# A change to a kernel

A Trainium2 kernel in raw Bass. Each change is traced through the code before it is run; then its result is given, and at the end why.

## The inputs

From the reference program:

~~~python
D_MODEL = 1024
BATCH = 1
SEQ = 512
DEPTH = 2
HEAD_DIM = 64
N_HEADS_A = 6
DILATED_PATTERNS = ((128, 1), (512, 4), (2048, 16))
N_HEADS_B = 6
Q_LORA_RANK = 384
KV_LORA_RANK = 256
QK_NOPE_DIM = 64
QK_ROPE_DIM = 32
V_HEAD_DIM = 64
ROPE_BASE = 10000.0
MLA_Q_BLOCK = 128
N_HEADS_C = 4
GRID_W = 64
NA_ROWS = 8
NA_COLS = 16
NA_COL_BLOCK = 16
NA_COL_SPAN = 32
WIDTH_A = N_HEADS_A * HEAD_DIM
WIDTH_B = N_HEADS_B * V_HEAD_DIM
WIDTH_C = N_HEADS_C * HEAD_DIM
MIX_WIDTH = WIDTH_A + WIDTH_B + WIDTH_C
SPLIT_SIZES = (WIDTH_A, WIDTH_A, WIDTH_A, Q_LORA_RANK, KV_LORA_RANK, QK_ROPE_DIM, WIDTH_C, WIDTH_C, WIDTH_C)
IN_COLS = sum(SPLIT_SIZES)
D_FF = 2816
N_EXPERTS = 8
TOP_K = 2
D_FF_EXPERT = 3584
MOE_BLOCK = 128
RMS_EPS = 1e-6
NEG_INF = -1e30
kernel_name = "hybrid_dilated_mla_neighbourhood_moe_encoder"
_drawn_inputs = setup_inputs
def setup_inputs(seed: int = 0) -> dict:
    key = jax.random.key(seed)
    ks = jax.random.split(key, 24)
    f32 = jnp.float32
    n_dense = (DEPTH + 1) // 2
    n_moe = DEPTH // 2
    res = (2 * DEPTH) ** -0.5
    def normal(k, shape, fan_in, gain=1.0):
        return jax.random.normal(k, shape, f32) * (gain * fan_in ** -0.5)
    def norm_gain(k, shape):
        return 1.0 + 0.02 * jax.random.normal(k, shape, f32)
    return {
        "x": jax.random.normal(ks[0], (BATCH, SEQ, D_MODEL), f32),
        "g_mix": norm_gain(ks[1], (DEPTH, D_MODEL)),
        "w_in": normal(ks[2], (DEPTH, D_MODEL, IN_COLS), D_MODEL),
        "g_q": norm_gain(ks[3], (DEPTH, Q_LORA_RANK)),
        "g_kv": norm_gain(ks[4], (DEPTH, KV_LORA_RANK)),
        "w_uq": normal(ks[5], (DEPTH, Q_LORA_RANK, N_HEADS_B * (QK_NOPE_DIM + QK_ROPE_DIM)), Q_LORA_RANK),
        "w_ukv": normal(ks[6], (DEPTH, KV_LORA_RANK, N_HEADS_B * (QK_NOPE_DIM + V_HEAD_DIM)), KV_LORA_RANK),
        "rpb": 0.1 * jax.random.normal(ks[7], (DEPTH, N_HEADS_C, 2 * NA_ROWS - 1, 2 * NA_COLS - 1), f32),
        "g_out_a": norm_gain(ks[8], (DEPTH, WIDTH_A)),
        "g_out_b": norm_gain(ks[9], (DEPTH, WIDTH_B)),
        "g_out_c": norm_gain(ks[10], (DEPTH, WIDTH_C)),
        "w_o": normal(ks[11], (DEPTH, MIX_WIDTH, D_MODEL), MIX_WIDTH, res),
        "g_ffn": norm_gain(ks[12], (DEPTH, D_MODEL)),
        "w1": normal(ks[13], (n_dense, D_MODEL, D_FF), D_MODEL),
        "w3": normal(ks[14], (n_dense, D_MODEL, D_FF), D_MODEL),
        "w2": normal(ks[15], (n_dense, D_FF, D_MODEL), D_FF, res),
        "w_router": normal(ks[16], (n_moe, D_MODEL, N_EXPERTS), D_MODEL),
        "e_w1": normal(ks[17], (n_moe, N_EXPERTS, D_MODEL, D_FF_EXPERT), D_MODEL),
        "e_w3": normal(ks[18], (n_moe, N_EXPERTS, D_MODEL, D_FF_EXPERT), D_MODEL),
        "e_w2": normal(ks[19], (n_moe, N_EXPERTS, D_FF_EXPERT, D_MODEL), D_FF_EXPERT, res),
        "g_final": norm_gain(ks[20], (D_MODEL,)),
    }
def setup_inputs(seed=0):
    import zlib
    import numpy as np
    out = dict(_drawn_inputs(seed))
    spreads = {}
    factors = {'g_q': 5.59,
     'g_kv': 3.313,
     'g_out_a': 4.992,
     'g_out_b': 4.04,
     'g_out_c': 5.026,
     'g_ffn': 3.173,
     'g_final': 2.965}
    for name, (base, spread) in spreads.items():
        noise = np.random.default_rng([zlib.crc32(name.encode()), seed]).standard_normal(out[name].shape)
        drawn = base * np.exp(spread * noise) if base else spread * noise
        out[name] = __import__('jax').numpy.asarray(drawn.astype(out[name].dtype))
    for name, factor in factors.items():
        out[name] = (out[name] * factor).astype(out[name].dtype)
    return out
~~~

## The kernel

This version passes the check below. Parts that the changes do not touch are left out, as marked.

~~~python
from contextlib import ExitStack
import concourse.bass as bass
from concourse import mybir
F32 = mybir.dt.float32
F32R = mybir.dt.float32r
U32 = mybir.dt.uint32
I32 = mybir.dt.int32
ALU = mybir.AluOpType
ACT = mybir.ActivationFunctionType
AX = mybir.AxisListType
P = 128
SEQ, D, LAYERS = 512, 1024, 2
NT = SEQ // P
ND = D // P
HD = 64
HA, HB, HC = 6, 6, 4
NH = HA + HB + HC
RQ, RKV, ROPE = 384, 256, 32
QKB = HD + ROPE
WA, WB, WC = HA * HD, HB * HD, HC * HD
IN_COLS = 3 * WA + RQ + RKV + ROPE + 3 * WC
COL_QA, COL_KA, COL_VA = 0, WA, 2 * WA
COL_B = 3 * WA
COL_QC = COL_B + RQ + RKV + ROPE
COL_KC, COL_VC = COL_QC + WC, COL_QC + 2 * WC
DB = RQ + RKV + ROPE
DFF = 2816
NE, DFE = 8, 3584
GRID, NAR, NAC = 64, 8, 16
EPS = 1e-6
NEG = -1e30
STRIP = 2 * SEQ - P
UNIT = 2 * P
NU = (2 * SEQ) // UNIT + NE - 1
PADW = 128
RING = 6144
T_ID = 0
T_EPS = T_ID + P
T_COS = T_EPS + 1
T_SIN = T_COS + NT * HB * 16
T_DIST = T_SIN + NT * HB * 16
T_AMASK = T_DIST + STRIP
T_CMASK = T_AMASK + STRIP
T_TRI = T_CMASK + GRID
T_ONES = T_TRI + P
T_UNIT = T_ONES + P
T_E = T_UNIT + NU * NE
T_W = T_E + NE
PAIRS = [("A", 0), ("A", 1), ("A", 2), ("B", 0), ("B", 1), ("B", 2), ("C", 0), ("C", 1)]
STEPS = NH * NT
FT = DFF // P
FE = DFE // P
ARENA = 25472
ROWS = 2 * D
FC = 4
CHUNKS = FE // FC
SLOTS = 7
SLOT = ND * FC * P
PARTS = 3 * CHUNKS
EHS = 4
GIVEN_GU, GIVEN_FREE, GIVEN_Y, GIVEN_TURN = FE, 4, 4, 2
Y_TURNS = {2: (0, 1), 4: (2, 3)}
CLASSES = [128, 132, 136, 140, 144, 148, 152, 156, 160, 168, 176, 184, 192, 208, 224, 256]
HIGH = -(1 << 12)
WS = 3
VS = 3
GROUPS = [(0, WA), (WA, WA + WB), (WA + WB, D)]
CH = DFF // UNIT
SLOPES = [2.0 ** (-8.0 * (h + 1) / HA) for h in range(HA)]
QSCALE = {"A": HD ** -0.5, "B": QKB ** -0.5, "C": HD ** -0.5}
ROT = 6
# ... lines 72 to 93 left out
def second_norm_jobs(l):
    j = []
    for t in range(NT + 2):
        j += [(("op", t, 1), "D")] if t < NT else []
        j += [(("h2", t - 1, i), "AD"[i]) for i in range(2)] if 1 <= t <= NT else []
        j += [(("lg", t - 2), "D")] if t >= 2 and l == LAYERS - 1 else []
    return j
def prep_jobs(p):
    if PAIRS[p][0] == "B":
        return [(("qk", p, w, i), "AD"[w]) for i in range(2) for w in range(2)]
    return [(("qk", p, w), "AD"[w]) for w in range(2)]
def prep_at(p, k):
    js = prep_jobs(p)
    at = [1, 2, 3, 4] if len(js) == 4 else [1, 3]
    return [js[at.index(k)]] if k in at else []
def dense_jobs():
    j = [((m, f), "AD"[m == "u"]) for f in range(FT) for m in ("g", "u")]
    j += [(("d", i, t), "D") for i in range(2) for t in range(NT)]
    return j
def moe_front_jobs():
    return [(("lt",), "D"), (("rk",), "D")]
def split_order():
    order = [("w", 0), ("w", 1), ("x", 0), ("w", 2), ("x", 1), ("x", 2), ("x", 3)]
    order += [("w", j) for j in range(WS, 2 * FT)] + [("h", 0), ("v", 0), ("v", 1)]
    for f in range(1, FT):
        order += [("h", f), ("v", f + 1)]
    return order + [("v", n) for n in range(FT + 1, 2 * FT)]
SPLITS = split_order()
def split_of(kind, j):
    return SPLITS.index((kind, j))
class Jobs:
    def __init__(self):
        self.at, self.who, self.nth, self.count = {}, [], [], {"A": 0, "D": 0, "X": 0}
# ... lines 127 to 137 left out
    def bank(self, *name):
        return self.at[name] % ROT
    def filled(self, *name):
        return self.at[name] + 1
    def emptied(self, *name):
        return self.nth[self.at[name]]
def trunk(nc, a):
    J = Jobs()
    ctx = ExitStack()
    with ctx:
        def sb(name, cols, dt=F32, rows=P):
            return ctx.enter_context(nc.sbuf_tensor(name, [rows, cols], dt))
        def sem(name):
            return ctx.enter_context(nc.semaphore(name))
        ps = ctx.enter_context(nc.psum_tensor("ps", [P, 8, 512], F32))
# ... lines 153 to 155 left out
        ring = sb("weight_ring", 2 * RING)
        gains = sb("gains", 3 * D + RQ + RKV)
        tab = sb("tables", T_W)
        small = sb("small", 256)
        A0_at = nc.sbuf_base
        A0 = sb("attention_arena", ARENA)
        off = [0]
        def part(n):
            s = off[0]
            off[0] += n
            assert off[0] <= ARENA, off[0]
            return A0[:, s:s + n]
# ... lines 168 to 182 left out
        on = lat[:, 0:NT * D].rearrange("p (t d) -> p t d", t=NT)
# ... lines 184 to 212 left out
        at = (FT + 22) * SEQ
# ... lines 214 to 216 left out
        rms = small[:, 12:24]
        rr = small[:, 24:36]
        mx = small[:, 36:40]
        nmx = small[:, 40:44]
        ls = small[:, 44:52].rearrange("p (b t) -> p b t", b=2)
        rl = small[:, 52:60].rearrange("p (b t) -> p b t", b=2)
        slot_at = [ring[:, SLOT * i:SLOT * (i + 1)] for i in range(3)] \
            + [A0[:, 4 * D + SLOT * i:4 * D + SLOT * (i + 1)] for i in range(SLOTS - 3)]
        gate_up = [v.rearrange("p (k c) -> p k c", k=ND) for v in slot_at]
        down = [v.rearrange("p (f c) -> p f c", f=FC) for v in slot_at]
        rows = A0[:, 0:ROWS].rearrange("p (b d) -> p b d", b=2)
        yrow = A0[:, ROWS:2 * ROWS].rearrange("p (b d) -> p b d", b=2)
        at = 4 * D + (SLOTS - 3) * SLOT
        yT = A0[:, at:at + ND * UNIT].rearrange("p (k s) -> p k s", k=ND)
        at += ND * UNIT
        eh = A0[:, at:at + EHS * UNIT].rearrange("p (f s) -> p f s", f=EHS)
        at += EHS * UNIT
        esil = A0[:, at:at + 2 * UNIT].rearrange("p (b s) -> p b s", b=2)
        at += 2 * UNIT
        logitT = A0[0:NE, at:at + SEQ]
        assert at + SEQ <= ARENA
        h4 = on
        XT = hT[:, 0:ND * UNIT].rearrange("p (k s) -> p k s", k=ND)
        back = A0[:, 0:8 * D].rearrange("p (n d) -> p n d", n=2 * NT)
        used = [0]
        def rt(*shape):
            n = 1
            for d in shape:
                n *= d
            v = gains[:, 2 * D + used[0]:2 * D + used[0] + n]
            used[0] += n
            return v.rearrange("p (a b) -> p a b", a=shape[0]) if len(shape) == 2 else v
        logit, top, lot0, lot1, both = (rt(NT, NE) for _ in range(5))
        pick = rt(NT * NE).bitcast(U32).rearrange("p (t e) -> p t e", t=NT)
        rank, hit = rt(NT, NE), rt(NT, NE)
        pickf, slotf = rt(NT, 2), rt(NT, 2)
        gap, eg, den, g0, g1 = (rt(NT) for _ in range(5))
        tile_cnt = rt(NT, NE)
        cnt, more, units, incl, excl, first, tot = (rt(NE) for _ in range(7))
        past, owns, left = rt(NU, NE), rt(NU, NE), rt(NU, NE)
        planf = rt(3 * NU + 2)
        plan = rt(3 * NU + 2).bitcast(I32)
        slot = rt(NT * 2).bitcast(U32)
        wr = rt(ND * NE).rearrange("p (k e) -> p k e", k=ND)
        rows_dram = nc.dram_tensor("rows_by_slot", [(NU + 2) * UNIT, D], F32).ap()
        y_dram = nc.dram_tensor("results_by_slot", [(NU + 1) * UNIT, D], F32).ap()
        pad_dram = nc.dram_tensor("padded_bias", [GRID, LAYERS * HC * 15, PADW], F32).ap()
        loaded = [sem("ring_loaded_0"), sem("ring_loaded_1")]
# ... lines 265 to 269 left out
        filled = sem("banks_filled")
        emptied = {"A": sem("banks_emptied_by_act"), "D": sem("banks_emptied_by_dve"), "X": sem("exponentials_done")}
# ... lines 272 to 276 left out
        pv_done = sem("head_steps_accumulated")
# ... lines 278 to 285 left out
        filled_before, router_in = sem("rows_filled_before_scatter"), sem("router_loaded")
        gates_sub, gates_exp, lots_ready = sem("gate_gap_ready"), sem("gate_exp_done"), sem("lots_ready")
        slots_ready, plan_ready, scattered = sem("slots_ready"), sem("plan_ready"), sem("rows_scattered")
        rows_in, slot_in = sem("unit_rows_loaded"), [sem(f"slot_loaded_{i}") for i in range(SLOTS)]
        turned, turn_out = sem("unit_turns_filled"), sem("unit_turns_emptied")
        gu_filled, e_silu, gu_free = sem("gate_up_filled"), sem("expert_silu_done"), sem("gate_up_banks_given")
        dn_done, y_out, y_stored = sem("down_steps_done"), sem("unit_results_emptied"), sem("results_stored")
        w2_used = sem("slices_of_w2_used")
        gathered = [sem(f"results_gathered_{t}") for t in range(NT)]
        final_gain, idle_set = sem("final_gain_loaded"), sem("idle_rows_set")
        entries = []
        def wsrc(ap, c0, n):
            return ap[:, c0:c0 + n].rearrange("(k p) c -> p k c", p=P)
        def entry(key, loads, last):
            entries.append((key, loads, last))
        for l in range(LAYERS):
# ... lines 302 to 322 left out
        n_of = {e[0]: n for n, e in enumerate(entries)}
# ... lines 324 to 328 left out
        def wview(key, i=0):
            n = n_of[key]
            o, k, c, _ = entries[n][1][i]
            s = (n % 2) * RING + o
            return ring[:, s:s + k * c].rearrange("p (k c) -> p k c", k=k)
        def layer_gains(l):
            return [(g_mix, a["g_mix"][l]), (g_ffn, a["g_ffn"][l]),
                    (g_out[:, 0:WA], a["g_out_a"][l]), (g_out[:, WA:WA + WB], a["g_out_b"][l]),
                    (g_out[:, WA + WB:], a["g_out_c"][l]), (g_q, a["g_q"][l]), (g_kv, a["g_kv"][l])]
        NG = 7
        block = ctx.enter_context(nc.Block())
        def parts_free(engine, kind, j):
            if kind == "w" and j >= WS:
                engine.wait_ge(filled, J.filled(0, "gu"[(j - WS) % 2], (j - WS) // 2))
            elif kind == "v" and j < VS:
                engine.wait_ge(filled, J.filled(0, "u", FT - 2 if j < 2 else FT - 1))
            elif kind == "v" and j - VS == FT - 1:
                engine.wait_ge(filled, J.filled(0, "d", 0, NT - 1))
            elif kind == "v":
                engine.wait_ge(w2_used, j - VS + 1 - (j - VS >= FT))
        @block.sync
        def _(sp):
            sp.dma_start(x3[:, 0, :], a["x"][0, 0:P, :]).then_inc(x_in[0], 16)
            sp.dma_start(tab[:, 0:T_COS], a["tables"][:, 0:T_COS]).then_inc(ident_in, 16)
            sp.dma_start(g_mix, a["g_mix"][0].partition_broadcast(P)).then_inc(mix_in, 16)
            sp.dma_start(x3[:, 1, :], a["x"][0, P:2 * P, :]).then_inc(x_in[1], 16)
            for n, (key, loads, last) in enumerate(entries):
                if n >= 2:
                    last_use = entries[n - 2][2]
                    if last_use[0] == "split":
                        sp.wait_ge(low_made, split_of(*last_use[1:]) + 1)
                    else:
                        sp.wait_ge(filled, J.filled(*last_use))
                for (o, k, c, src) in loads:
                    s = (n % 2) * RING + o
                    sp.dma_start(ring[:, s:s + k * c].rearrange("p (k c) -> p k c", k=k), src)\
                        .then_inc(loaded[n % 2], 16)
                if n == 0:
                    for t in range(2, NT):
                        sp.dma_start(x3[:, t, :], a["x"][0, t * P:(t + 1) * P, :]).then_inc(x_in[t], 16)
                    sp.dma_start(tab[:, T_COS:], a["tables"][:, T_COS:]).then_inc(tab_in, 16)
            sp.wait_ge(router_in, 16)
            L = LAYERS - 1
            sp.wait_ge(filled, J.filled(L, "h2", NT - 1, 1))
            def load_part(e, p):
                c, m = divmod(p, 3)
                if m < 2:
                    src = a[("e_w1", "e_w3")[m]][0][e][:, c * FC * P:(c + 1) * FC * P].rearrange("(k p) c -> p k c", p=P)
                    sp.dma_start(gate_up[p % SLOTS], src).then_inc(slot_in[p % SLOTS], 16)
                else:
                    src = a["e_w2"][0][e][c * FC * P:(c + 1) * FC * P, :].rearrange("(f p) c -> p f c", p=P)
                    sp.dma_start(down[p % SLOTS], src).then_inc(slot_in[p % SLOTS], 16)
            def slot_used(u, p):
                c, m = divmod(p, 3)
                sp.wait_ge(dn_done if m == 2 else gu_filled, u * FE + (c * FC + FC + GIVEN_GU))
            for p in range(SLOTS):
                load_part(0, p)
            sp.wait_ge(plan_ready, 1)
            n_units = sp.value_load(plan[0:1, 2 * NU:2 * NU + 1], min_val=1, max_val=NU)
            with sp.Fori(0, NU) as u:
                with sp.If(u < n_units):
                    e = sp.value_load(plan[0:1, bass.ds(u, 1)], min_val=0, max_val=NE - 1)
                    nxt = sp.value_load(plan[0:1, bass.ds(u + 2 * NU + 1, 1)], min_val=0, max_val=NE - 1)
                    for p in range(SLOTS, PARTS):
# ... lines 393 to 399 left out
                with sp.Else():
                    sp.dma_start(y_dram[bass.ds(u * UNIT + UNIT, UNIT), :], a["x"][0][0:UNIT, :]).then_inc(idle_set, 16)
            for t in range(NT):
                sp.wait_ge(fin_ready, t + 1)
                sp.dma_start(a["out"][0][t * P:(t + 1) * P, :], x3[:, t, :]).then_inc(out_done, 16)
            sp.wait_ge(out_done, 16 * NT)
        @block.gpsimd
        def _(pool):
# ... lines 408 to 416 left out
            pool.dma_start(pad_dram.rearrange("c r w -> r c w"),
                           padt.unsqueeze(1).to_broadcast([LAYERS * HC * 15, GRID, PADW])).then_inc(pad_out, 16)
            pool.wait_ge(pad_out, 16)
            halves = 0
            for l in range(LAYERS):
                for n in range(HA + HC):
                    if l and n == 0:
                        pool.wait_ge(filled, J.filled(0, "d", 1, NT - 1))
                    if l or n >= 2:
                        m = l * (HA + HC) + n - 2
# ... lines 427 to 437 left out
                    else:
# ... lines 439 to 447 left out
                        cm = tab[:, T_CMASK:T_CMASK + GRID].unsqueeze(1).to_broadcast([P, 14, GRID])
                        nc.gpsimd.tensor_tensor(b3, b3, cm, ALU.add).then_inc(strip_ready, 1)
                if l == 0:
                    for i in range((NU + 1) * UNIT // SEQ):
                        pool.dma_start(rows_dram[UNIT + i * SEQ:UNIT + (i + 1) * SEQ, :], a["x"][0]).then_inc(filled_before, 16)
                    pool.wait_ge(gains_free, 1)
                    for dst, src in layer_gains(1):
                        pool.dma_start(dst, src.partition_broadcast(P)).then_inc(gains_in, 16)
            pool.wait_ge(y_ready, LAYERS * NT)
            pool.dma_start(wr, a["w_router"][0].rearrange("(k p) e -> p k e", p=P)).then_inc(router_in, 16)
            pool.dma_start(g_mix, a["g_final"].partition_broadcast(P)).then_inc(final_gain, 16)
            pool.wait_ge(filled_before, 16 * ((NU + 1) * UNIT // SEQ))
            pool.wait_ge(h_ready, 2 * LAYERS * NT)
            pool.wait_ge(slots_ready, 1)
            for t in range(NT):
                for j in range(2):
                    pool.indirect_dma_start(rows_dram, bass.IndirectOffsetOnAxis(ap=slot[:, 2 * t + j:2 * t + j + 1], axis=0),
                                            h4[:, t, :], None).then_inc(scattered, 16)
            pool.wait_ge(plan_ready, 1)
            n_units = pool.value_load(plan[0:1, 2 * NU:2 * NU + 1], min_val=1, max_val=NU)
            pool.wait_ge(scattered, 16 * 2 * NT)
            pool.dma_start(rows, rows_dram[UNIT:2 * UNIT, :].rearrange("(b p) d -> p b d", p=P)).then_inc(rows_in, 16)
            with pool.Fori(0, NU) as u:
                with pool.If(u < n_units):
                    pool.wait_ge(turned, u * 8 + 4)
                    pool.dma_start(rows, rows_dram[bass.ds(u * UNIT + 2 * UNIT, UNIT), :]
                                   .rearrange("(b p) d -> p b d", p=P)).then_inc(rows_in, 16)
            pool.wait_ge(y_stored, n_units * 16 + 32)
            pool.sem_inc(idle_set, 16)
# ... lines 477 to 485 left out
        def _(pe):
            pe.wait_ge(ident_in, 16)
            def take(*name):
                n = J.at[name]
                if n >= ROT:
                    pe.wait_ge(emptied[J.who[n - ROT]], J.nth[n - ROT])
                return ps[:, n % ROT, :]
            def arrived(key):
                n = n_of[key]
                pe.wait_ge(loaded[n % 2], full_at[n])
            def emptied_upto(*name):
                pe.wait_ge(emptied[J.who[J.at[name]]], J.emptied(*name))
            def turn(job, srcs):
                b = take(*job)
                for i, s in enumerate(srcs):
                    w = s.shape[1]
                    last = nc.tensor.transpose(b[0:w, i * P:(i + 1) * P], s, ident)
                last.then_inc(filled, 1)
            def rows_times(job, lhsT, w, kt, t, c0, n):
                b = take(*job)
                for k in range(kt):
                    last = nc.tensor.matmul(b[:, 0:n], lhsT[:, k, t * P:(t + 1) * P], w[:, k, c0:c0 + n],
                                            start=(k == 0), stop=(k == kt - 1))
                last.then_inc(filled, 1)
            def cols_times(job, w, c0):
                b = take(*job)
                for k in range(ND):
                    last = nc.tensor.matmul(b[:, :], w[:, k, c0:c0 + P], hT3[:, k, :],
                                            start=(k == 0), stop=(k == ND - 1))
                last.then_inc(filled, 1)
            def parts_made(n):
                pe.wait_ge(low_made, n + 1)
                pe.wait_ge(high_made, n + 1)
            def norm_turn(l, name, t):
                rows = h4 if name == "h2" else mixed
                pe.wait_ge(h_ready, (2 * l + (name == "h2")) * NT + t + 1)
                for i in range(2):
                    turn((l, name, t, i), [rows[:, t, (4 * i + k) * P:(4 * i + k + 1) * P] for k in range(4)])
            def turned_rows_stored(l, name, t):
                emptied_upto(l, name, t, 0)
                emptied_upto(l, name, t, 1)
            def prep(l, name):
                p, w = name[1], name[2]
                kind, pp = PAIRS[p]
                if kind == "B":
                    h = 2 * pp + name[3]
                    src = kvn4 if w else qn4
                    turn((l,) + name, [src[:, t, h, 0:QKB] for t in range(NT)])
                    return
                key = (l, "qk" + kind)
                arrived(key)
                cols_times((l,) + name, wview(key), (WA if kind == "A" else WC) * w + P * pp)
            def logits(t):
                turned_rows_stored(LAYERS - 1, "h2", t)
                b = take(LAYERS - 1, "lg", t)
                for k in range(ND):
                    last = nc.tensor.matmul(b[0:NE, 0:P], wr[:, k, :], hT3[:, k, t * P:(t + 1) * P],
                                            start=(k == 0), stop=(k == ND - 1))
                last.then_inc(filled, 1)
            for l in range(LAYERS):
# ... lines 546 to 574 left out
                def scores(g):
                    h, t = divmod(g, NT)
                    p, i = divmod(h, 2)
                    kind = PAIRS[p][0]
                    rows = QKB if kind == "B" else HD
                    if t == 0:
                        for name, _ in prep_jobs(p):
                            emptied_upto(l, *name)
                    b = take(l, "S", g)
                    nc.tensor.matmul(b[:, :], qk5[0:rows, p % 2, 0, i, t * P:(t + 1) * P],
                                     qk5[0:rows, p % 2, 1, i, :], start=True, stop=True).then_inc(filled, 1)
# ... lines 586 to 638 left out
                if l == 0:
                    for j in range(2 * FT):
                        b = take(l, "gu"[j % 2], j // 2)
                        parts_made(max(split_of("w", j), split_of("x", NT - 1)))
                        for k in range(ND):
                            for w, xx in ((1, xh3), (0, xl3), (0, xh3)):
                                last = nc.tensor.matmul(b, w5[:, j % WS, w, k, :], xx[:, k, :],
                                                        start=(k == 0 and w == 1), stop=(k == ND - 1 and xx is xh3 and w == 0))
                        last.then_inc(filled, 1)
                    for i in range(2):
                        banks = []
                        def product(f, t):
                            v = v_parts[(i * FT + f) % VS]
                            parts = ((hl3[f], 0), (hh3[:, f, :], 1), (hh3[:, f, :], 0))
                            for n, (h, j) in enumerate(parts):
                                last = nc.tensor.matmul(banks[t], h[:, t * P:(t + 1) * P], v[:, j, :],
                                                        start=(f == 0 and n == 0), stop=(f == FT - 1 and n == 2))
                            return last
                        behind = VS if i else 0
                        for f in range(FT - behind):
                            parts_made(max(split_of("v", i * FT + f), split_of("h", f)))
                            for t in range(NT):
# ... lines 661 to 663 left out
                                if f == FT - 1:
                                    last.then_inc(filled, 1)
                                elif t == NT - 1:
                                    last.then_inc(w2_used, 1)
                        if behind:
                            parts_made(len(SPLITS) - 1)
                            for t in range(NT):
                                for f in range(FT - behind, FT):
                                    last = product(f, t)
                                last.then_inc(filled, 1)
            pe.sem_inc(gu_filled, GIVEN_GU)
            pe.sem_inc(dn_done, GIVEN_GU)
# ... lines 676 to 678 left out
            for t in range(NT):
                last = nc.tensor.transpose(b[:, t * NE:(t + 1) * NE], logitT[:, t * P:(t + 1) * P], ident[0:NE, 0:NE])
            last.then_inc(filled, 1)
            pe.wait_ge(lots_ready, 1)
            b = take(l, "rk")
            every = both.rearrange("p t e -> p (t e)")
            nc.tensor.matmul(b[:, 0:NT * NE], tri, every, start=True, stop=True)
            nc.tensor.matmul(b[:, P:P + NT * NE], ones, every, start=True, stop=True).then_inc(filled, 1)
            pe.wait_ge(plan_ready, 1)
            pe.wait_ge(emptied["D"], J.emptied(l, "rk"))
            n_units = pe.value_load(plan[0:1, 2 * NU:2 * NU + 1], min_val=1, max_val=NU)
            def rows_turned(i):
                for k in range(2):
                    for r in range(2):
                        last = nc.tensor.transpose(ps[:, 6 + i % 2, (2 * k + r) * P:(2 * k + r + 1) * P],
                                                   rows[:, r, (2 * i + k) * P:(2 * i + k + 1) * P], ident)
                last.then_inc(turned, 1)
            def next_rows_turned(u, i):
                pe.wait_ge(rows_in, u * 16 + 32)
                pe.wait_ge(turn_out, u * 8 + (4 + i + 3 + GIVEN_TURN))
                rows_turned(i)
            def results_turned(u, i):
                pe.wait_ge(y_out, u * 4 + GIVEN_Y)
                pe.wait_ge(turn_out, u * 8 + (i + 3 + GIVEN_TURN))
                for r in range(2):
                    for k in range(2):
                        last = nc.tensor.transpose(ps[:, 6 + i % 2, (2 * r + k) * P:(2 * r + k + 1) * P],
                                                   yT[:, 2 * i + k, r * P:(r + 1) * P], ident)
                last.then_inc(turned, 1)
            def part_in(u, p):
                pe.wait_ge(slot_in[p % SLOTS], (u * (PARTS // SLOTS) + (p // SLOTS + 1)) * 16)
            def gate_up_step(u, f, n):
                c, i = divmod(f, FC)
                pe.wait_ge(gu_free, u * FE + (f - 1 + GIVEN_FREE))
                for m in range(2):
                    if i == 0:
                        part_in(u, 3 * c + m)
                    w = gate_up[(3 * c + m) % SLOTS]
                    for k in range(ND):
                        last = nc.tensor.matmul(ps[:, f % 2, m * UNIT:m * UNIT + n], w[:, k, i * P:(i + 1) * P],
                                                XT[:, k, 0:n], start=(k == 0), stop=(k == ND - 1))
                last.then_inc(gu_filled, 1)
            def down_step(u, f, n):
                c, i = divmod(f, FC)
                if i == 0:
                    part_in(u, 3 * c + 2)
                if f == 0:
                    pe.wait_ge(y_out, u * 4 + GIVEN_Y)
                pe.wait_ge(gu_free, u * FE + (f + 1 + GIVEN_FREE))
                w = down[(3 * c + 2) % SLOTS]
                for d in range(ND):
                    at = (d % 2) * UNIT
                    last = nc.tensor.matmul(ps[:, 2 + d // 2, at:at + n], w[:, i, d * P:(d + 1) * P], eh[:, f % EHS, 0:n],
                                            start=(f == 0 and d % 2 == 0), stop=(f == FE - 1), skip_group_check=True)
                last.then_inc(dn_done, 1)
            def unit_body(u, n):
                pe.wait_ge(turn_out, u * 8 + (4 + GIVEN_TURN))
                for f in range(FE):
                    if f == FE - 1:
# ... lines 738 to 744 left out
                    if f:
                        down_step(u, f - 1, n)
                next_rows_turned(u, 2)
                next_rows_turned(u, 3)
                down_step(u, FE - 1, n)
                return back
            pe.wait_ge(rows_in, 16)
            for i in range(4):
                pe.wait_ge(turn_out, i - 1 + GIVEN_TURN)
                rows_turned(i)
            at_unit = pe.alloc_register("unit")
            only_pe = [mybir.EngineType.PE]
            def body_of(n):
                return f"unit_of_up_to_{n}"
            pe.reg_mov(at_unit, 0)
            pe.addr_align(256, offset=0, max_nops=0)
# ... lines 761 to 784 left out
        def _(act):
            def bank(*name):
                act.wait_ge(filled, J.filled(*name))
                return ps[:, J.bank(*name), :]
            def copy_out(dst, job, n=512):
                nc.scalar.copy(dst, bank(*job)[:, 0:n]).then_inc(emptied["A"], 1)
            roots = [0, 0]
            def root(n):
                roots[0] += 1
                act.wait_ge(sq_done, roots[0])
                nc.scalar.activation(rms[:, 0:n], ssq[:, 0:n], ACT.Sqrt).then_inc(rms_ready, 1)
            links = [0]
            def square(src, col, scratch=hr[:, 1, :]):
                n = src.shape[1]
                if links[0]:
                    act.wait_ge(act_link, links[0])
                links[0] += 1
                nc.scalar.activation(scratch[:, 0:n], src, ACT.Square, scale=n ** -0.5,
                                     accum_out=ssq[:, col:col + 1]).then_inc(act_link, 1)
            def own_root(c0, c1):
                roots[1] += 1
                act.wait_ge(act_link, links[0])
                nc.scalar.activation(rms[:, c0:c1], ssq[:, c0:c1], ACT.Sqrt, bias=eps).then_inc(rms_ready, 1)
            def x_root(t, *scratch):
                square(x3[:, t, :], t, *scratch)
                own_root(t, t + 1)
            def group(l, i):
                c0, c1 = GROUPS[i]
                act.wait_ge(o_out, l * NH + c1 // HD)
                for t in range(NT):
                    square(on[:, t, c0:c1], 3 * t + i)
            act.wait_ge(ident_in, 16)
            def split(job):
                l, name, t, i = job
                return hT3[:, 4 * i:4 * i + 4, t * P:(t + 1) * P]
            def prep(l, name):
                p, w = name[1], name[2]
                kind, pp = PAIRS[p]
                if kind == "B":
                    b = bank(l, *name)
                    nc.scalar.copy(qk5[0:QKB, p % 2, 0, name[3], :], b[0:QKB, :]).then_inc(emptied["A"], 1)
                    return
                b = bank(l, *name)
                for i in range(2):
                    last = nc.scalar.mul(qk5[0:HD, p % 2, 0, i, :], b[i * HD:(i + 1) * HD, :], QSCALE[kind])
                last.then_inc(emptied["A"], 1)
            def prep_mine(js, l):
                for name, who in js:
                    if who == "A":
                        prep(l, name)
            def first_norm_turned(l, t):
                if t < NT:
                    copy_out(split((l, "hT", t, 0)), (l, "hT", t, 0))
                if t:
                    copy_out(cn[:, t - 1, 0:RQ], (l, "cb", t - 1, 0), RQ)
            def second_norm_turned(l, t):
                copy_out(split((l, "h2", t, 0)), (l, "h2", t, 0))
                if l == 0:
                    high_part("x", t)
            def high_part(kind, j):
                if (kind, j) not in SPLITS:
                    return
                n = split_of(kind, j)
                act.wait_ge(masked, n + 1)
                if kind in "xh":
                    act.wait_ge(low_made, n + 1)
                else:
                    parts_free(act, kind, j)
                dst = {"x": lambda: xh3[:, :, j * P:(j + 1) * P], "w": lambda: w5[:, j % WS, 0, :, :],
                       "h": lambda: hh3[:, j, :], "v": lambda: v_parts[j % VS][:, 0, :]}[kind]()
                src = high[:, n % 2] if kind in "xw" else high[:, n % 2].rearrange("p k c -> p (k c)")[:, 0:SEQ]
                nc.scalar.copy(dst, src).then_inc(high_made, 1)
            def expo(l, g):
                h, t = divmod(g, NT)
                act.wait_ge(nmax_ready, l * STEPS + g + 1)
                if l * STEPS + g >= 3:
                    ll, gg = divmod(l * STEPS + g - 3, STEPS)
                    act.wait_ge(filled, J.filled(ll, "PT", gg))
                if t == 0 and l * NH + h >= 2:
                    act.wait_ge(o_out, l * NH + h - 1)
                src = ps[:, J.bank(l, "S", g), :] if PAIRS[h // 2][0] == "B" else sc[:, g % 2, :]
                nc.scalar.activation(pr[:, g % 3, :], src, ACT.Exp, bias=nmx[:, g % 4:g % 4 + 1],
                                     accum_out=ls[:, h % 2, t:t + 1]).then_inc(emptied["X"], 1)
            for l in range(LAYERS):
# ... lines 869 to 891 left out
                for g in range(STEPS):
                    if g % 2 == 0:
                        b = bank(l, "PT", g)
                        if l * STEPS + g >= 2:
                            act.wait_ge(pv_done, l * STEPS + g - 1)
                        nc.scalar.copy(pt[:, 0, :], b).then_inc(emptied["A"], 1)
                    if g + 2 < STEPS:
# ... lines 899 to 903 left out
                group(l, 2)
                own_root(0, 3 * NT)
                for t in range(NT):
                    copy_out(split((l, "yT", t, 0)), (l, "yT", t, 0))
                for t in range(NT):
                    act.wait_ge(emptied["D"], J.emptied(l, "op", t, 1))
                    x_root(t, A0[:, NT * D:NT * D + D])
                    if l == 0 and t < WS:
                        high_part("w", t)
                    if t:
                        second_norm_turned(l, t - 1)
                second_norm_turned(l, NT - 1)
                if l == 0:
# ... lines 917 to 934 left out
            def rows_out(u, i, before):
                act.wait_ge(turned, u * 8 + (before + i + 1))
                nc.scalar.copy(XT[:, 2 * i:2 * i + 2, :], ps[:, 6 + i % 2, :]).then_inc(turn_out, 1)
            def results_out(u, i):
                act.wait_ge(turned, u * 8 + (4 + i + 1))
                if i == 0:
                    act.wait_ge(y_stored, u * 16 + 16)
                nc.scalar.copy(yrow[:, :, 2 * P * i:2 * P * (i + 1)],
                               ps[:, 6 + i % 2, :].rearrange("p (r c) -> p r c", r=2)).then_inc(turn_out, 1)
                if i == 3:
                    act.wait_ge(turn_out, u * 8 + (8 + GIVEN_TURN))
                    act.dma_start(y_dram[bass.ds(u * UNIT, UNIT), :].rearrange("(b p) d -> p b d", p=P), yrow)\
                        .then_inc(y_stored, 16)
            for i in range(4):
                rows_out(0, i, 0)
            with act.Fori(0, NU) as u:
                with act.If(u < n_units):
                    for f in range(FE):
                        act.wait_ge(gu_filled, u * FE + (f + 1 + GIVEN_GU))
                        act.wait_ge(gu_free, u * FE + (f - 1 + GIVEN_FREE))
                        nc.scalar.activation(esil[:, f % 2, :], ps[:, f % 2, 0:UNIT], ACT.Silu).then_inc(e_silu, 1)
                        for i in Y_TURNS.get(f, ()):
                            results_out(u, i)
# ... lines 958 to 965 left out
        def _(dve):
            links = [0]
            def link(ins):
                links[0] += 1
                ins.then_inc(dve_link, 1)
                dve.wait_ge(dve_link, links[0])
            def bank(*name):
                dve.wait_ge(filled, J.filled(*name))
                return ps[:, J.bank(*name), :]
            def copy_out(dst, job, n=512):
                nc.vector.tensor_copy(dst, bank(*job)[:, 0:n]).then_inc(emptied["D"], 1)
            def square(src, scratch, col, width):
                link(nc.vector.tensor_tensor_reduce(scratch, src, src, 1.0 / width, 0.0, ALU.mult, ALU.add,
                                                    ssq[:, col:col + 1]))
            roots = [0]
            def roots_in(c0, c1):
                roots[0] += 1
                dve.wait_ge(rms_ready, roots[0])
                link(nc.vector.reciprocal(rr[:, c0:c1], rms[:, c0:c1]))
            def inverse(n):
                nc.vector.tensor_scalar(ssq[:, 0:n], ssq[:, 0:n], EPS, None, ALU.add).then_inc(sq_done, 1)
                roots_in(0, n)
            def norm_rows(l, name, gain, ready, between):
                out = h4 if name == "h2" else mixed
                def normed(t):
                    roots_in(t, t + 1)
                    nc.vector.scalar_tensor_tensor(out=out[:, t, :], in0=x3[:, t, :], scalar=rr[:, t:t + 1],
                                                   in1=gain, op0=ALU.mult, op1=ALU.mult).then_inc(h_ready, 1)
                if name == "h2":
                    for t in range(NT + 2):
# ... lines 996 to 1053 left out
            def head_out(l, h):
                p, i = divmod(h, 2)
                kind, pp = PAIRS[p]
                dve.wait_ge(emptied["X"], l * STEPS + NT * h + NT)
                link(nc.vector.reciprocal(rl[:, h % 2, :], ls[:, h % 2, :]))
                dve.wait_ge(pv_done, l * STEPS + NT * h + NT)
                c = ROPE if kind == "B" else HD * i
                o = ps[:, ROT + h % 2, :].rearrange("p (t c) -> p t c", t=NT)[:, :, c:c + HD]
                r = rl[:, h % 2, :].unsqueeze(2).to_broadcast([P, NT, HD])
                nc.vector.tensor_tensor(on[:, :, h * HD:(h + 1) * HD], o, r, ALU.mult).then_inc(o_out, 1)
            def rotate(x1, x2, cos, sin, n):
                w = [sc_flat[:, i * 384:i * 384 + n * 16].rearrange("p (n c) -> p n c", c=16) for i in range(2)]
                w += [st_flat[:, i * 384:i * 384 + n * 16].rearrange("p (n c) -> p n c", c=16) for i in range(2)]
                for dst, s, f in ((w[0], x1, cos), (w[1], x2, sin), (w[2], x1, sin), (w[3], x2, cos)):
                    last = nc.vector.tensor_tensor(dst, s, f, ALU.mult)
                link(last)
                nc.vector.tensor_tensor(x1, w[0], w[1], ALU.subtract)
                return nc.vector.tensor_tensor(x2, w[2], w[3], ALU.add)
            sc_flat = soft[:, 5 * SEQ:7 * SEQ]
            st_flat = soft[:, 3 * SEQ:5 * SEQ]
            def add_to_x(l, job, t, i):
                xs = x3[:, t, 512 * i:512 * i + 512]
                nc.vector.tensor_tensor(xs, bank(l, *job), xs, ALU.add).then_inc(emptied["D"], 1)
# ... lines 1077 to 1109 left out
            def attention_added(t):
                add_to_x(l, ("op", t, 1), t, 1)
                if l == 0 and t < WS:
                    low_part("w", t)
            def second_norm_between(t):
                if 1 <= t <= NT:
                    copy_out(hT3[:, 4:8, (t - 1) * P:t * P], (l, "h2", t - 1, 1))
                    if l == 0:
                        low_part("x", t - 1)
                if t >= 2 and l == LAYERS - 1:
                    logits_out(t - 2)
            def logits_out(t):
                V.tensor_copy(logitT[:, t * P:(t + 1) * P], bank(LAYERS - 1, "lg", t)[0:NE, 0:P])\
                    .then_inc(emptied["D"], 1)
            tt, V = nc.vector.tensor_tensor, nc.vector
            for l in range(LAYERS):
                def latent(t):
                    copy_out(cn[:, t, RQ:DB], (l, "cb", t, 1), RKV + ROPE)
# ... lines 1128 to 1160 left out
                        nc.vector.tensor_copy(kv[:, :, QKB:160], b[:, :, 1, :]).then_inc(emptied["D"], 1)
# ... lines 1162 to 1179 left out
                        nc.vector.tensor_copy(pt[:, 1, :], b).then_inc(emptied["D"], 1)
# ... lines 1181 to 1225 left out
            link(last)
            tt(gap, top[:, :, 1], top[:, :, 0], ALU.subtract).then_inc(gates_sub, 1)
            link(V.tensor_copy(pickf, pick[:, :, 0:2]))
            eno = tab[:, T_E:T_E + NE].unsqueeze(1).to_broadcast([P, NT, NE])
            for j, lot in enumerate((lot0, lot1)):
                last = tt(lot, eno, pickf[:, :, j:j + 1].to_broadcast([P, NT, NE]), ALU.is_equal)
            link(last)
            tt(both, lot0, lot1, ALU.add).then_inc(lots_ready, 1)
            dve.wait_ge(gates_exp, 1)
            link(V.tensor_scalar(den, eg, 1.0, None, ALU.add))
            link(V.reciprocal(g0, den))
            link(tt(g1, eg, g0, ALU.mult))
            b = bank(l, "rk")
            V.tensor_copy(rank, b[:, 0:NT * NE].rearrange("p (t e) -> p t e", t=NT))
            V.tensor_copy(tile_cnt, b[:, P:P + NT * NE].rearrange("p (t e) -> p t e", t=NT)).then_inc(emptied["D"], 1)
            dve.wait_ge(emptied["D"], J.emptied(l, "rk"))
            for t in range(1, NT):
                link(tt(tile_cnt[:, t, :], tile_cnt[:, t, :], tile_cnt[:, t - 1, :], ALU.add))
            tt(rank[:, 1:, :], rank[:, 1:, :], tile_cnt[:, 0:NT - 1, :], ALU.add)
            link(V.tensor_copy(cnt, tile_cnt[:, NT - 1, :]))
            V.tensor_scalar(more, cnt, float(UNIT), None, ALU.is_gt)
            link(V.tensor_scalar(units, cnt, 0.0, None, ALU.is_gt))
            link(tt(units, units, more, ALU.add))
            link(V.tensor_scalar(units[:, 0:1], units[:, 0:1], 1.0, None, ALU.max))
            link(V.tensor_tensor_scan(incl, tab[:, T_ONES:T_ONES + NE], units, 0.0, ALU.mult, ALU.add))
# ... lines 1251 to 1253 left out
            for j, lot in enumerate((lot0, lot1)):
                link(tt(hit, lot, rank, ALU.mult))
                link(V.tensor_reduce(slotf[:, :, j], hit, AX.X, ALU.add))
            V.tensor_scalar(slot, slotf.rearrange("p t j -> p (t j)"), float(UNIT), None, ALU.add).then_inc(slots_ready, 1)
            unit = tab[:, T_UNIT:T_UNIT + NU * NE].rearrange("p (u e) -> p u e", u=NU)
            def over(v):
                return v.unsqueeze(1).to_broadcast([P, NU, NE])
# ... lines 1261 to 1275 left out
            dve.wait_ge(plan_ready, 1)
            dve.wait_ge(emptied["D"], J.emptied(l, "rk"))
            V.memset(yT.rearrange("p k s -> p (k s)"), 0.0).then_inc(y_out, GIVEN_Y)
            dve.sem_inc(gu_free, GIVEN_FREE)
            n_units = dve.value_load(plan[0:1, 2 * NU:2 * NU + 1], min_val=1, max_val=NU)
            with dve.Fori(0, NU) as u:
                with dve.If(u < n_units):
                    for f in range(FE):
                        dve.wait_ge(e_silu, u * FE + (f + 1))
                        dve.wait_ge(dn_done, u * FE + (f - EHS + 1 + GIVEN_GU))
                        tt(eh[:, f % EHS, :], ps[:, f % 2, UNIT:2 * UNIT], esil[:, f % 2, :], ALU.mult).then_inc(gu_free, 1)
                    dve.wait_ge(dn_done, u * FE + (FE + GIVEN_GU))
                    dve.wait_ge(turned, u * 8 + 8)
                    for i in range(4):
                        V.tensor_copy(yT[:, 2 * i:2 * i + 2, :].rearrange("p k s -> p (k s)"), ps[:, 2 + i, :]).then_inc(y_out, 1)
# ... lines 1291 to 1306 left out
    tab = np.zeros((P, T_W), np.float32)
# ... lines 1308 to 1311 left out
    for at, f in ((T_COS, np.cos), (T_SIN, np.sin)):
# ... lines 1313 to 1327 left out
_INS = ["x", "g_mix", "w_in", "g_q", "g_kv", "w_uq", "w_ukv", "rpb", "g_out_a", "g_out_b", "g_out_c", "w_o",
        "g_ffn", "w1", "w3", "w2", "w_router", "e_w1", "e_w3", "e_w2", "g_final"]
def kernel(**inputs):
# ... lines 1331 to 1336 left out
    for name in _INS + ["tables"]:
        v = shape_tables() if name == "tables" else _np.ascontiguousarray(inputs[name])
        arrays[f"in_{name}_dram"] = v
        aps[name] = nc.dram_tensor(f"in_{name}_dram", v.shape, _mybir.dt.from_np(v.dtype), kind="ExternalInput").ap()
    aps["out"] = nc.dram_tensor("out_0_dram", (1, SEQ, D), F32, kind="ExternalOutput").ap()
# ... lines 1342 to 1345 left out
~~~

## The check

Each version is built for the chip and then run in the instruction-level simulator with its race detector on. The run must end, and the outputs must be finite and agree with the reference within bounds. A version can fail by a data race, a semaphore race, a deadlock, NaN or inf, wrong values, a read of memory that it has not written, or a refusal by the build. The simulator fills memory that was never written with NaN and refuses most reads of bytes that still belong to an earlier tile.

## Change 1, to the kernel above

~~~diff
--- before.py
+++ after.py
@@ -220,8 +220,8 @@
         nmx = small[:, 40:44]
         ls = small[:, 44:52].rearrange("p (b t) -> p b t", b=2)
         rl = small[:, 52:60].rearrange("p (b t) -> p b t", b=2)
-        slot_at = [ring[:, SLOT * i:SLOT * (i + 1)] for i in range(3)] \
-            + [A0[:, 4 * D + SLOT * i:4 * D + SLOT * (i + 1)] for i in range(SLOTS - 3)]
+        slot_at = [A0[:, 4 * D + SLOT * i:4 * D + SLOT * (i + 1)] for i in range(SLOTS - 3)] \
+            + [ring[:, SLOT * i:SLOT * (i + 1)] for i in (2, 1, 0)]
         gate_up = [v.rearrange("p (k c) -> p k c", k=ND) for v in slot_at]
         down = [v.rearrange("p (f c) -> p f c", f=FC) for v in slot_at]
         rows = A0[:, 0:ROWS].rearrange("p (b d) -> p b d", b=2)
@@ -234,8 +234,9 @@
         esil = A0[:, at:at + 2 * UNIT].rearrange("p (b s) -> p b s", b=2)
         at += 2 * UNIT
         logitT = A0[0:NE, at:at + SEQ]
-        assert at + SEQ <= ARENA
+        assert at + SEQ <= ARENA and EHS == NT
         h4 = on
+        hot = A0[:, at - 2 * UNIT - EHS * UNIT:at - 2 * UNIT].rearrange("p (t s) -> p t s", t=NT)
         XT = hT[:, 0:ND * UNIT].rearrange("p (k s) -> p k s", k=ND)
         back = A0[:, 0:8 * D].rearrange("p (n d) -> p n d", n=2 * NT)
         used = [0]
@@ -255,6 +256,7 @@
         cnt, more, units, incl, excl, first, tot = (rt(NE) for _ in range(7))
         past, owns, left = rt(NU, NE), rt(NU, NE), rt(NU, NE)
         planf = rt(3 * NU + 2)
+        hot_at = rt(NT)
         plan = rt(3 * NU + 2).bitcast(I32)
         slot = rt(NT * 2).bitcast(U32)
         wr = rt(ND * NE).rearrange("p (k e) -> p k e", k=ND)
@@ -292,6 +294,7 @@
         dn_done, y_out, y_stored = sem("down_steps_done"), sem("unit_results_emptied"), sem("results_stored")
         w2_used = sem("slices_of_w2_used")
         gathered = [sem(f"results_gathered_{t}") for t in range(NT)]
+        hot_ready = sem("places_in_first_unit_ready")
         final_gain, idle_set = sem("final_gain_loaded"), sem("idle_rows_set")
         entries = []
         def wsrc(ap, c0, n):
@@ -367,9 +370,7 @@
                     for t in range(2, NT):
                         sp.dma_start(x3[:, t, :], a["x"][0, t * P:(t + 1) * P, :]).then_inc(x_in[t], 16)
                     sp.dma_start(tab[:, T_COS:], a["tables"][:, T_COS:]).then_inc(tab_in, 16)
-            sp.wait_ge(router_in, 16)
             L = LAYERS - 1
-            sp.wait_ge(filled, J.filled(L, "h2", NT - 1, 1))
             def load_part(e, p):
                 c, m = divmod(p, 3)
                 if m < 2:
@@ -381,8 +382,15 @@
             def slot_used(u, p):
                 c, m = divmod(p, 3)
                 sp.wait_ge(dn_done if m == 2 else gu_filled, u * FE + (c * FC + FC + GIVEN_GU))
-            for p in range(SLOTS):
+            sp.wait_ge(pv_done, LAYERS * STEPS)
+            for p in range(SLOTS - 3):
                 load_part(0, p)
+            assert n_of[(L, "o", 0)] % 2 == 1
+            sp.wait_ge(filled, J.filled(L, "op", NT - 1, 0))
+            load_part(0, SLOTS - 3)
+            sp.wait_ge(filled, J.filled(L, "op", NT - 1, 1))
+            load_part(0, SLOTS - 2)
+            load_part(0, SLOTS - 1)
             sp.wait_ge(plan_ready, 1)
             n_units = sp.value_load(plan[0:1, 2 * NU:2 * NU + 1], min_val=1, max_val=NU)
             with sp.Fori(0, NU) as u:
@@ -466,7 +474,6 @@
             pool.wait_ge(plan_ready, 1)
             n_units = pool.value_load(plan[0:1, 2 * NU:2 * NU + 1], min_val=1, max_val=NU)
             pool.wait_ge(scattered, 16 * 2 * NT)
-            pool.dma_start(rows, rows_dram[UNIT:2 * UNIT, :].rearrange("(b p) d -> p b d", p=P)).then_inc(rows_in, 16)
             with pool.Fori(0, NU) as u:
                 with pool.If(u < n_units):
                     pool.wait_ge(turned, u * 8 + 4)
@@ -684,8 +691,18 @@
             every = both.rearrange("p t e -> p (t e)")
             nc.tensor.matmul(b[:, 0:NT * NE], tri, every, start=True, stop=True)
             nc.tensor.matmul(b[:, P:P + NT * NE], ones, every, start=True, stop=True).then_inc(filled, 1)
+            pe.wait_ge(emptied["D"], J.emptied(l, "rk"))
+            for i in range(4):
+                pe.wait_ge(turn_out, i - 1 + GIVEN_TURN)
+                for k in range(2):
+                    for t in range(NT):
+                        if i == 0 and k == 0:
+                            pe.wait_ge(hot_ready, t + 1)
+                        last = nc.tensor.matmul(ps[:, 6 + i % 2, k * UNIT:(k + 1) * UNIT],
+                                                h4[:, t, (2 * i + k) * P:(2 * i + k + 1) * P], hot[:, t, :],
+                                                start=(t == 0), stop=(t == NT - 1))
+                last.then_inc(turned, 1)
             pe.wait_ge(plan_ready, 1)
-            pe.wait_ge(emptied["D"], J.emptied(l, "rk"))
             n_units = pe.value_load(plan[0:1, 2 * NU:2 * NU + 1], min_val=1, max_val=NU)
             def rows_turned(i):
                 for k in range(2):
@@ -694,7 +711,7 @@
                                                    rows[:, r, (2 * i + k) * P:(2 * i + k + 1) * P], ident)
                 last.then_inc(turned, 1)
             def next_rows_turned(u, i):
-                pe.wait_ge(rows_in, u * 16 + 32)
+                pe.wait_ge(rows_in, u * 16 + 16)
                 pe.wait_ge(turn_out, u * 8 + (4 + i + 3 + GIVEN_TURN))
                 rows_turned(i)
             def results_turned(u, i):
@@ -748,10 +765,6 @@
                 next_rows_turned(u, 3)
                 down_step(u, FE - 1, n)
                 return back
-            pe.wait_ge(rows_in, 16)
-            for i in range(4):
-                pe.wait_ge(turn_out, i - 1 + GIVEN_TURN)
-                rows_turned(i)
             at_unit = pe.alloc_register("unit")
             only_pe = [mybir.EngineType.PE]
             def body_of(n):
@@ -907,7 +920,7 @@
                     copy_out(split((l, "yT", t, 0)), (l, "yT", t, 0))
                 for t in range(NT):
                     act.wait_ge(emptied["D"], J.emptied(l, "op", t, 1))
-                    x_root(t, A0[:, NT * D:NT * D + D])
+                    x_root(t, A0[:, NT * D:NT * D + D] if l == 0 else yT[:, ND // 2:, :].rearrange("p k s -> p (k s)"))
                     if l == 0 and t < WS:
                         high_part("w", t)
                     if t:
@@ -1241,7 +1254,12 @@
             dve.wait_ge(emptied["D"], J.emptied(l, "rk"))
             for t in range(1, NT):
                 link(tt(tile_cnt[:, t, :], tile_cnt[:, t, :], tile_cnt[:, t - 1, :], ALU.add))
-            tt(rank[:, 1:, :], rank[:, 1:, :], tile_cnt[:, 0:NT - 1, :], ALU.add)
+            link(tt(rank[:, 1:, :], rank[:, 1:, :], tile_cnt[:, 0:NT - 1, :], ALU.add))
+            place = tab[:, T_DIST + SEQ:T_DIST + SEQ + UNIT]
+            link(tt(hot_at, rank[:, :, 0], place[:, 0:1].to_broadcast([P, NT]), ALU.add))
+            for t in range(NT):
+                V.tensor_scalar(hot[:, t, :], place, hot_at[:, t:t + 1], both[:, t, 0:1], ALU.is_equal, ALU.mult)\
+                    .then_inc(hot_ready, 1)
             link(V.tensor_copy(cnt, tile_cnt[:, NT - 1, :]))
             V.tensor_scalar(more, cnt, float(UNIT), None, ALU.is_gt)
             link(V.tensor_scalar(units, cnt, 0.0, None, ALU.is_gt))
~~~

### Trace

1. Hunks in order.
- `slot_at`: slots 0..3 are now in `A0`, slots 4, 5, 6 are ring pieces 2, 1, 0.
- `hot`: a view of `A0` beside `logitT`, plus an assert.
- `hot_at = rt(NT)`: 4 more columns in `gains`.
- New semaphore `hot_ready`.
- SP: the `router_in` and `h2` waits go; `pv_done`, `op` and a parity assert come in.
- Pool: the first `rows` load goes.
- PE: 32 one-hot matmuls into banks 6 and 7; the `rows_in` threshold drops by 16; the first `rows_turned` loop goes.
- ACT: another `x_root` scratch for layer 1.
- DVE: `rank` linked, `hot_at`, four writes of `hot`.

2. Addresses. SLOT is 8*4*128 = 4096 columns. `A0` slots 0..3 fill 4096..20480. Then `yT` is 20480..22528, `eh` 22528..23552, `esil` 23552..24064, `logitT` 24064..24576, inside 25472. At the new line `at` is 24064, so `hot` is 24064-512-1024 = 22528 up to 23552: exactly `eh`, 4 x 256. It does not meet `logitT`. `eh` is written only after `e_silu`, which follows `gu_filled`, which PE raises after the hot matmuls. The reuse is ordered.

3. `gains`: the `rt` total was 786 and becomes 790 of 3712-2048 = 1664. `wr` starts at 726 in that region, still within the old output gains, and is loaded after `y_ready` 8. It fits, and the shift is harmless.

4. Does the new SP wait release the ring too early? The assert puts `("o", 0)` in the odd half, 6144..12288. Slot 4 is ring 8192..12288 and waits for `op` (NT-1, 0), the last reader of that half. Slots 5 (4096..8192) and 6 (0..4096) wait for `op` (NT-1, 1). `filled` is raised by PE matmuls, which the Trainium skill on TensorE says complete in program order. The ring loads are covered.

5. Are the `A0` slots free after `pv_done` 128? The count is 2*64 steps, and ACT's own wait `l * STEPS + g - 1` shows one increment per step. At 128 the scores, exponentials, turned probabilities and values have all been consumed. `head_out` then reads PSUM and `small`, and writes `on`. `on` must lie outside 4096..20480: the old version also loaded those columns with no wait for the scatter of `h4`, and the pool holds `rows` (columns 0..2048) until `scattered`. What else may still run is `group(l, 2)`, with scratch `hr[:, 1, :]`. The place of `hr` is in left-out lines, so no overlap can be shown.

6. The old layer-1 scratch `A0[:, NT * D:NT * D + D]`, 4096..5120, would have met slot 0. The replacement is `yT[:, 4:, :]`, 21504..22528: 1024 contiguous columns, outside every slot and outside `hot`. Writer order: ACT squares, `own_root` waits on `act_link`, `rms_ready` goes to DVE, and DVE clears `yT` much later. That closes it.

7. Removed SP waits. `router_in` on SP could not order PE's earlier read of `wr` in `logits`, since behind that wait SP signals PE only through `slot_in`, awaited afterwards. PE's own wait is in left-out lines. The `h2` wait protected slot memory, replaced by steps 4 and 5.

8. The one-hot values. `hot_at = rank[:, :, 0] + place[:, 0]`, then `place[s] == hot_at` times `both[:, t, 0:1]`. This needs `place[s] - place[0] = s`. The strip has 896 columns, and 512..767 is used. If column c stands for the distance c-384-p, then column 512 gives 128-p, at least 1 for p = 127, so an absolute value would not fold. The sign and the table itself are in `shape_tables`, left out. Values are small integers, exact in fp32. Ranks of 256 or more match nothing, and such tokens belong to a later unit. `units[:, 0:1]` is at least 1, so unit 0 is expert 0, which agrees with `load_part(0, p)`.

9. DVE ordering. The Trainium skill on VectorE warns that back-to-back DVE instructions do not make a read-after-write safe. Here `rank` is linked before `hot_at`, and `hot_at` before the `hot` writes. `both` is ordered through `lots_ready`, PE and the `rk` bank wait. The two pointer scalars are both fp32, so they share one dtype, as the skill demands. `rank` is changed again only after `hot_at` has finished.

10. PE. For i = 0, k = 0, the waits on `hot_ready` 1..4 cover all of `hot`. Shapes: `lhsT` 128 tokens x 128 features, `hot` 128 x 256, output 128 x 256 at columns k*256. Does the second `start` in a bank spoil the first half? Group k = 0 has ended by then; the skill on PSUM says only bits are cleared, not data. The layout equals the old (2k+r)*128, so `rows_out` puts features 2i and 2i+1 into `XT`. Rows without a token become 0, not NaN.

11. Banks 6 and 7: i = 0, 1, 2, 3 wait for `turn_out` 1, 2, 3, 4 (`i - 1 + GIVEN_TURN`), so i = 2 follows ACT's first copy. Could this hang before `plan_ready`? `hot` needs `gates_exp` and the `rk` bank, both reached earlier, and the plan needs nothing later from PE in the printed lines. No cycle appears.

12. `rows_in`: the pool's load for u = 0 is now the first increment, 16, and `next_rows_turned(0, i)` waits 16; u = 10 waits 176, the eleventh load. That load overwrites columns 0..2048, where `h4` seems to lie. It waits for `turned` 4, after the last hot matmul, and for `scattered`. `yrow` is written only after `turned` 5. Closed by `pool.wait_ge(turned, u * 8 + 4)`.

13. The unit loop: 21 parts over 7 slots, so `part_in` and the index p % 7 are unchanged. `back` spans 0..8192 and meets columns 4096..8192, formerly slot 3 and now slot 0. The final gather is in left-out lines; a wait naming slot 3 alone would no longer cover a late prefetch. Nothing printed shows one.

14. Weighing. No printed line fails. The riskiest new access is the slot load into `A0` after `pv_done` 128, closed for the attention buffers by that count. Open are `hr`, the sign of the distance strip and the gather's wait. The forecast is a pass, with a data race as the likeliest alternative.

Verdict before the run: it passes the check (chance of passing: 66 in 100).

### Result

The version failed with a data race.

~~~text
RaceCondition: Single-core race (core 0)
WRITE(attention_arena) without proper synchronization with prior op READ(attention_arena) that updates rows_scattered to 96, but this WRITE only waited on rows_scattered >= 0. The prior op is SDMA packets on SWDGE queue 0 (qPoolDynamic) engines 0,1,2,3,4,5,6,7,8,9,10,11,12,13,14,15 (#44 on engine 0).
Prior Instruction I-477 :  PL DMACopy out=[dt.float32@rows_by_slot_set:[[1024, 3328], [1, 1024]]] in=[dt.float32@attention_arena_set+2048:[[25472, 128], [1, 1024]], dt.uint32@gains_set+2771:[[3712, 128], [1, 1]], R[Pool_last_index_475]] queue=qPoolDynamic mode=Copy oob_is_err=True cce_op=AluOpType.bypass single_packet=False ant_dge_precooked=False  update:S[rows_scattered]+=16
Current Instruction I-21478 : ACT TensorCopy wait:S[results_stored]>=R[Activation_tmp_21475] out=[dt.float32@attention_arena_set+2048:[[25472, 128], [1024, 2], [1, 256]]] in=[dt.float32@ps_set+3072:[[4096, 128], [1, 512]]]  update:S[unit_turns_emptied]++1
~~~

## Trying a fix

The message puts ACT's `yrow` copy, a write at arena column 2048, against the sixth scatter's read there. `rows_scattered` 96 belongs to that read: t = 2, j = 1 reads `h4[:, 2, :]`. The ACT copy knows only `rows_scattered >= 0`; its own wait is on `results_stored`. The pool used to await all eight scatters, 128, before the first `rows` load, and PE's `rows_in` wait carried this through `turned` to ACT. Deleting that load and raising the first four `turned` from the hot matmuls cut the chain: `results_out(0, 0)` runs at f = 2, ahead of `next_rows_turned`. Its `turned` and `y_stored` waits cover PE's reads, not the DMA's. A wait for 128 must precede the first `yrow` copy. Inside `results_out` it leaves the early first-unit turns alone; `rows` loads already have theirs.

~~~diff
--- before.py
+++ after.py
@@ -953,4 +953,5 @@
                 if i == 0:
                     act.wait_ge(y_stored, u * 16 + 16)
+                    act.wait_ge(scattered, 16 * 2 * NT)
                 nc.scalar.copy(yrow[:, :, 2 * P * i:2 * P * (i + 1)],
                                ps[:, 6 + i % 2, :].rearrange("p (r c) -> p r c", r=2)).then_inc(turn_out, 1)
~~~

Eight scatters of 16 make exactly 128, so ACT cannot write `yrow` while any of them reads `h4`; i = 1, 2, 3 follow in ACT's order. In the printed lines the scatters need nothing that ACT produces after this wait, so no cycle appears. The main risk is a hidden second race: the final gather writes columns 4096..8192, now slot 0 instead of slot 3, and is itself in left-out lines. A last prefetch could meet it. Chance of passing: 66 in 100.

The patched version passed the check.

The passing run bears out that the scatters that read `yrow`'s columns, those of tiles t = 2 and 3, must be complete before ACT's copy. All eight scatters raise one semaphore, so only its full count of 128 shows this for the last of them. The patched version was not run on a chip. The wait cures the fault and keeps the one-hot first unit. It gives up the overlap of ACT's work from f = 2 of the first unit with scatters still in flight. Later units wait for a count already reached. The gather's order was only guessed at as a risk; the passing run showed no fault there.

## Why change 1 failed

Before a compute engine may overwrite the bytes that a DMA reads, the DMA's completion must be known to it, directly or through a chain of waits. PE's own reads of `h4` say nothing of that. By the Trainium skill on DMA, only the full completion count shows that the transfers are done. Before the change, `pe.wait_ge(rows_in, 16)` protected `yrow`, because the pool issued that load only after its wait for `scattered` 128. In the first unit `results_out` copies the `yT` that DVE cleared, so on a chip zeros could enter the rows scattered for later units: likely harm, not run.

The trace in hindsight. Step 12 went wrong. It set down "where `h4` seems to lie" for columns 0..2048 and "`yrow` is written only after `turned` 5", then closed on `pool.wait_ge(turned, u * 8 + 4)`, which orders the pool's own load. `h4` holds 4 x 1024 columns, so its tiles t = 2 and 3 are the columns of `yrow`, and the step did not ask whether `turned` 5 still stood behind the scatters.

Step 7 listed SP's removed waits, but no step listed what the removed `pe.wait_ge(rows_in, 16)` had brought with it. Step 5 named the pool's wait for `scattered` and did not ask whether ACT had one.

Step 14's "No printed line fails" was false: the copy in `results_out` is printed, and its write to `yrow` is in neither the riskiest access nor the list of open points.

To carry over. When a change takes out an operation and the wait on its completion, list what its issuer had waited for first. Then check that every later write to memory which that earlier work reads or writes, and every later read of memory which it writes, is still ordered after it in some other way.
